# A change to a kernel

A Trainium2 kernel in Tile. Each change is traced through the code before it is run; then its result is given, and at the end why.

## The inputs

From the reference program:

~~~python
D_MODEL = 1024
BATCH = 1
SEQ = 1024
DEPTH = 1
RET_HEADS = 4
RET_DK = 256
RET_DV = 512
RET_CHUNK = 128
RET_QK_W = RET_HEADS * RET_DK
RET_V_W = RET_HEADS * RET_DV
ATT_GROUPS = ((128, 1), (512, 4), (2048, 16))
N_ATT_GROUPS = len(ATT_GROUPS)
ATT_HEADS_PER_GROUP = 4
ATT_HEAD_DIM = 128
ATT_GROUP_W = ATT_HEADS_PER_GROUP * ATT_HEAD_DIM
N_ATT_HEADS = N_ATT_GROUPS * ATT_HEADS_PER_GROUP
REL_BUCKETS = 32
REL_MAX_DIST = 2048
D_FF = 4 * D_MODEL
N_BRANCHES = 2
RMS_EPS = 1e-6
GN_EPS = 1e-5
ROPE_BASE = 10000.0
IN_SIZES = ([RET_QK_W, RET_QK_W, RET_V_W, RET_V_W]
            + [ATT_GROUP_W] * (3 * N_ATT_GROUPS)
            + [D_MODEL] * N_BRANCHES)
IN_COLS = sum(IN_SIZES)
IN_OFFSETS = [sum(IN_SIZES[:i + 1]) for i in range(len(IN_SIZES) - 1)]
kernel_name = "hybrid_retention_dilated_attn_block"
_drawn_inputs = setup_inputs
def setup_inputs(seed: int = 0) -> dict:
    key = jax.random.key(seed)
    ks = jax.random.split(key, 18)
    nrm = jax.random.normal
    f32 = jnp.float32
    return {
        "x": nrm(ks[0], (BATCH, SEQ, D_MODEL), f32),
        "c": nrm(ks[1], (BATCH, D_MODEL), f32),
        "w_ada": nrm(ks[2], (DEPTH, D_MODEL, 6 * D_MODEL), f32) * D_MODEL ** -0.5,
        "b_ada": nrm(ks[3], (DEPTH, 6 * D_MODEL), f32) * 0.02,
        "norm1_g": 1.0 + 0.02 * nrm(ks[4], (DEPTH, D_MODEL), f32),
        "w_in": nrm(ks[5], (DEPTH, D_MODEL, IN_COLS), f32) * D_MODEL ** -0.5,
        "rel_bias": nrm(ks[6], (REL_BUCKETS, N_ATT_HEADS), f32) * 0.5,
        "ret_gn_g": 1.0 + 0.02 * nrm(ks[7], (DEPTH, RET_V_W), f32),
        "ret_gn_b": 0.02 * nrm(ks[8], (DEPTH, RET_V_W), f32),
        "w_ret_out": nrm(ks[9], (DEPTH, RET_V_W, D_MODEL), f32) * RET_V_W ** -0.5,
        "w_att_out": nrm(ks[10], (DEPTH, ATT_GROUP_W, D_MODEL), f32) * ATT_GROUP_W ** -0.5,
        "w_o": nrm(ks[11], (DEPTH, D_MODEL, D_MODEL), f32) * D_MODEL ** -0.5,
        "norm2_g": 1.0 + 0.02 * nrm(ks[12], (DEPTH, D_MODEL), f32),
        "w_ff1": nrm(ks[13], (DEPTH, D_MODEL, D_FF), f32) * D_MODEL ** -0.5,
        "w_ff2": nrm(ks[14], (DEPTH, D_FF, D_MODEL), f32) * D_FF ** -0.5,
        "norm_f_g": 1.0 + 0.02 * nrm(ks[15], (D_MODEL,), f32),
    }
def setup_inputs(seed=0):
    import zlib
    import numpy as np
    out = dict(_drawn_inputs(seed))
    spreads = {}
    factors = {'norm1_g': 5.291,
     'ret_gn_g': 21.418,
     'ret_gn_b': 21.525,
     'norm2_g': 13.749,
     'norm_f_g': 21.063,
     'rel_bias': 14.762}
    for name, (base, spread) in spreads.items():
        noise = np.random.default_rng([zlib.crc32(name.encode()), seed]).standard_normal(out[name].shape)
        drawn = base * np.exp(spread * noise) if base else spread * noise
        out[name] = __import__('jax').numpy.asarray(drawn.astype(out[name].dtype))
    for name, factor in factors.items():
        out[name] = (out[name] * factor).astype(out[name].dtype)
    return out
~~~

## The kernel

This version passes the check below. Parts that the changes do not touch are left out, as marked.

~~~python
import itertools
import math
from contextlib import ExitStack
import numpy as np
import concourse.bass as bass
import concourse.tile as tile
from concourse import mybir
from concourse._compat import with_exitstack
F32 = mybir.dt.float32
F32R = mybir.dt.float32r
AF = mybir.ActivationFunctionType
ALU = mybir.AluOpType
AX = mybir.AxisListType
P = 128
D = 1024
S = 1024
# ... lines 17 to 19 left out
NC = S // C
# ... lines 21 to 43 left out
class Steps:
# ... lines 45 to 48 left out
    def mark(self):
        self.marks.append(sum(len(loads) for loads, _, _ in self.steps))
    def add(self, body, loads=(), manual=False):
        self.steps.append((list(loads), body, manual))
    def run(self, pre):
# ... lines 54 to 69 left out
        def prepare(s, room, only=False):
# ... lines 71 to 73 left out
            while len(results[s]) < len(loads):
# ... lines 75 to 83 left out
                results[s].append(prep(raws.pop(state["used"])))
# ... lines 85 to 87 left out
        for s, (loads, body, manual) in enumerate(self.steps):
# ... lines 89 to 106 left out
def block_kernel(ctx, tc, io, stop=None, dbg=None):
    nc = tc.nc
    ctx.enter_context(tc.manual_schedule())
    def fv(t):
        return t.bitcast(F32)
# ... lines 112 to 156 left out
    def split_w(raw):
        hi = whl.tile([P, 1024], F32R, tag="wh", name=raw.name + "h")
        lo = whl.tile([P, 1024], F32R, tag="wl", name=raw.name + "l")
        nc.scalar.copy(hi, raw)
# ... lines 161 to 163 left out
    def mm3(outs, w, xs, first, last, skip=False):
        wh, wl = w
        for o, (xh, xl) in zip(outs, xs):
            nc.tensor.matmul(o, wl, xh, start=first, stop=False, skip_group_check=skip)
        for o, (xh, xl) in zip(outs, xs):
            nc.tensor.matmul(o, wh, xl, start=False, stop=False, skip_group_check=skip)
        for o, (xh, xl) in zip(outs, xs):
            nc.tensor.matmul(o, wh, xh, start=False, stop=last, skip_group_check=skip)
# ... lines 172 to 175 left out
    BANK = {"11": 0, "12": 0, "s1": 1, "s4": 1, "s2": 2, "s3": 3, "22": 3}
    class Blocks:
# ... lines 178 to 182 left out
        def prep(self, *items):
            for q, n in items:
# ... lines 185 to 198 left out
                nc.scalar.copy(t[:, :512], src)
# ... lines 200 to 207 left out
        def mm(self, q, n, ms=range(4)):
            if self.low and self.low[:2] == (q, n):
                self.flush()
            bank = BANK[n]
            ps = self.ps.setdefault(q, [None] * 4)
            if ps[bank] is None:
                ps[bank] = ps_s(f"{self.name}p{q}{bank}")
            t, kind = self.w[q, n]
            for m in ms:
                mm3([ps[bank]], (t[:, m * P:m * P + P], t[:, 512 + m * P:512 + m * P + P]), [self.x[OPERAND[n], m]],
                    m == 0 and n not in ("12", "s4", "22"), m == 3, True)
            if ms[-1] == 3 and self.kept(kind):
                self.slots.append(kind)
        def post(self, q, n):
            a, d, b, c = self.ps[q]
            if n == "11":
                self.t[q] = self.temps(f"{self.name}t{q}")
                nc.scalar.copy(self.t[q][0], a)
                return
            u, v = self.t[q]
            if n == "s1":
                nc.scalar.copy(v, d)
# ... lines 230 to 244 left out
        def run(self, items, sums, before=lambda q, n: None, after=lambda q, n: None, ahead=()):
            items_ahead = lambda i: i + 1 < len(items) and items[i + 1][1] in ahead
            for i, (q, n) in enumerate(items):
# ... lines 248 to 263 left out
    hh = [hpool.tile([P, S], F32R, name=f"hh{k}") for k in range(NK)]
    hl = [hpool.tile([P, S], F32R, name=f"hl{k}") for k in range(NK)]
# ... lines 266 to 269 left out
    cs = right0.tile([P, 2, S], F32, name="cossin")
# ... lines 271 to 286 left out
    def rstd_rows(acc, name, pool, meanwhile=None):
        nb = acc.shape[1] // P
        ss = ps_s(name + "ss")
        for b in range(nb):
# ... lines 291 to 293 left out
        return rstd_of(ss[:, :nb], name, pool)
    def rstd_of(ss, name, pool):
        nb = ss.shape[1]
        rs = pool.tile([P, 8], F32, tag="rs", bufs=2, name=name + "rs")
        nc.vector.tensor_scalar(rs[:, :nb], ss, 1.0 / D, RMS_EPS, op0=ALU.mult, op1=ALU.add)
        nc.gpsimd.tensor_tensor(rs[:, :nb], rs[:, :nb], mhalf[:, :nb], op=ALU.pow)
        return rs
    def rstd_bcast(rs, b0, nb, name):
        rb = ps_s(name + "rb")
        for b in range(nb):
            nc.tensor.matmul(rb[:, b * P:(b + 1) * P], rs[:, b0 + b:b0 + b + 1].to_broadcast([P, P]),
                             ident, start=True, stop=True)
        return rb[:, :nb * P]
# ... lines 307 to 354 left out
    def bias_rows(g):
        ps = ps_s(f"pb{g}")[:12, :384]
        nc.tensor.matmul(ps, rel[:33], bias_cut(onehot, g)[:33], start=True, stop=True)
        r = bias_cut(rows, g)[:12]
        nc.scalar.copy(r, ps)
    def bias_out(g):
        for a in range(4):
            src = brow_d[g][4 * g + a:4 * g + a + 1]
            nc.sync.dma_start(bias_d[g][a], src.to_broadcast([P, 384]))
    def mod1(k, parts=(SC1, SH1)):
        for i in parts:
# ... lines 366 to 381 left out
    def h1_scale(k, j=None):
        ts = slice(0, S) if j is None else slice(512 * j, 512 * j + 512)
# ... lines 384 to 386 left out
        nc.scalar.activation(hh[k][:, ts], t, AF.Identity, bias=mods[:, SH1 + k:SH1 + k + 1])
# ... lines 388 to 390 left out
    def proj_mm(ps, w, ks=range(NK), order=range(NK)):
        outs = ps if isinstance(ps, list) else [ps[:, 0, :], ps[:, 1, :]]
        for i in ks:
            mm3(outs, wk(w, order[i]), hx[order[i]], i == 0, i == NK - 1)
# ... lines 395 to 398 left out
    def at(gen, n, call):
        for i, _ in enumerate(gen):
# ... lines 401 to 406 left out
    def weave(main, n, fill, m, lag=0, rest=True):
        done = 0
        for i, _ in enumerate(main):
# ... lines 410 to 415 left out
    R = {}
    def open_ret():
        x_ctx.close()
        R["p"] = ret_ctx.enter_context(tc.tile_pool(name="ret", bufs=1, reuse_waits="tile"))
# ... lines 420 to 425 left out
    R_SMALL = {"sm": ([P, C], F32, 1), "kh": ([P, 2, P], F32R, 1), "kl": ([P, 2, P], F32R, 1), "smh": ([P, C], F32R, 2),
# ... lines 427 to 430 left out
        shape, dt, bufs = R_SMALL[n]
# ... lines 432 to 465 left out
    def gn_signs():
        for i, v in enumerate((VC_GNG, VC_GNB)):
# ... lines 468 to 475 left out
    qk_d = [dram.tile([P, 4, S], F32, name=f"qkd{h}") for h in range(H)]
# ... lines 477 to 498 left out
    def jit_qk(i):
# ... lines 500 to 505 left out
        nc.scalar.copy(t[:, 0], src)
        nc.gpsimd.tensor_sub(t[:, 1], src, fv(t[:, 0]))
        hd["j", i] = t
    def s_kt(i):
# ... lines 510 to 513 left out
        ps = ps_s(f"sT{h}{c}")
        for i in range(2):
            nc.tensor.matmul(ps[:, :2 * C], t[:, 0, 2 + i, :], t[:, :, i, :], start=i == 0, stop=False,
                             skip_group_check=True)
            nc.tensor.matmul(ps[:, :C], t[:, 1, 2 + i, :], t[:, 0, i, :], start=False, stop=i == 1,
                             skip_group_check=True)
# ... lines 520 to 524 left out
    def s_halves(g):
        h, c = divmod(g, NC)
        ps, pk = hd.pop(("sk", g))
        if pk is not None:
            kd = ct[:, CS_KDEC + h:CS_KDEC + h + 1]
            kh, kl = (r_small(n, f"{h}{c}") for n in ("kh", "kl"))
            nc.scalar.mul(kh, pk, kd)
            nc.vector.scalar_tensor_tensor(flat(kl), flat(pk), kd, fv(flat(kh)), op0=ALU.mult, op1=ALU.subtract)
            hd["k", g] = (kh, kl)
        sm, smh, sml = (r_small(n, f"{h}{c}") for n in ("sm", "smh", "sml"))
        nc.scalar.copy(sm, ps[:, :C])
# ... lines 536 to 538 left out
        def rest():
            nc.scalar.copy(smh, sm)
            return lambda: nc.vector.tensor_sub(sml, sm, fv(smh))
        return rest
    def on_T(h, c):
        po = ps_s(f"oT{h}{c}", (P, 4, P))
        on = hd["o", h, c]
        if c == 0:
            hd["on", h] = [etile(f"on{h}{e}") for e in range(4)]
        for e in range(4):
            nc.tensor.transpose(po[:, e, :], on[:, e * P:(e + 1) * P], ident)
        for e in range(4):
            nc.scalar.copy(hd["on", h][e][:, c * C:(c + 1) * C], po[:, e, :])
    def u_scaled(h, e):
        i, t = h * 4 + e, hd["on", h][e]
        for hf in range(2):
            neg = 16 if hf == i % 2 else 0
            b = t[:, 512 * hf:512 * hf + 512]
            nc.scalar.activation(b, b, AF.Identity, scale=gnv[0][:, neg + i:neg + i + 1],
                                 bias=gnv[1][:, neg + i:neg + i + 1])
# ... lines 559 to 566 left out
    def norm_bias(g):
        h, c = divmod(g, NC)
        _, ba, gr = hd["o", h, c]
        nb = R["p"].tile([P, 1], F32, tag="nb", bufs=2, name=f"nb{h}{c}")
        nc.vector.scalar_tensor_tensor(nb, ba[:, 0:1], -1.0, gr, op0=ALU.mult, op1=ALU.mult)
        hd["nb"] = nb
    def normed(g):
        h, c = divmod(g, NC)
        po, _, gr = hd["o", h, c]
        nb = hd.pop("nb")
        on = R["p"].tile([P, DV], F32, tag="on", bufs=2, name=f"onm{h}{c}")
        nc.scalar.activation(on, po, AF.Identity, scale=gr, bias=nb)
# ... lines 579 to 582 left out
    def chunk(h, c, ahead, w=None):
# ... lines 584 to 605 left out
        ks = ((0, 1, 2, 3), (4, 5), (6,), (7,))[c] if g < 4 else range(2 * (c % 4), 2 * (c % 4) + 2)
        early = int(c % 4 > 0)
        gated = h > 0 and 1 < c < 6
        def gates(ks):
            proj_mm(hd["rgp"], hd["rgw"], ks, (1, 3, 5, 7, 0, 2, 4, 6))
        if g == 0:
            gates(ks[:1])
            s_kt(0)
            s_halves(0)()()
            gates(ks[1:2])
# ... lines 616 to 619 left out
        vh, vl = hd["v", g][:, 0], hd["v", g][:, 1]
        st, sh, sl = R["state"], R["sh"], R["sl"]
        if c < NC - 1:
            kh, kl = hd["k", g]
            kv = ps_mm(f"kv{h}{c}")
            for i in range(2):
                mm3([kv[:, i]], (kh[:, i, :], kl[:, i, :]), [(vh, vl)], True, True)
        gates(ks[:early])
# ... lines 628 to 639 left out
        if c > 0:
            t = hd["j", g]
            for i in range(2):
                mm3([po], (t[:, 0, i, :], t[:, 1, i, :]), [(sh[:, i, :], sl[:, i, :])], i == 0, False)
        mm3([po], hd["s", g], [(vh, vl)], c == 0, True)
        if c < NC - 1:
            nc.scalar.copy(flat(sh), flat(kv if c == 0 else st))
# ... lines 647 to 650 left out
        if c % 4 == 0:
            gates(ks[early if g else 2:])
        if g > 1:
            on_T(*divmod(g - 2, NC))
        if c % 4:
            gates(ks[early:])
# ... lines 657 to 679 left out
    va_d = [dram.tile([S, 512], F32, name=f"vad{g}") for g in range(3)]
    aq_d = {(p, g, a): dram.tile([P, S], F32, name=f"aqd{p}{g}{a}") for p in range(2) for g in range(3) for a in range(2)}
    h12_d = [dram.tile([P, 2, 512], F32, name=f"h12d{m}") for m in range(4)]
    av = {}
    def av_k(g, k, w):
# ... lines 685 to 687 left out
        if g == 0:
            parts = ((hh, 0), (hl, 0), (hh, 1)) if k == 0 else ((hh, 1), (hh, 0), (hl, 0))
            groups = (parts[:1], parts[1:2], parts[2:]) if k == 0 else (parts[:2], parts[2:])
        else:
            parts = ((hh, 1), (hh, 0), (hl, 0))
            groups = (parts,)
        for group in groups:
            for c in range(NC):
                for x, j in group:
                    nc.tensor.matmul(av[g][c], x[k][:, c * C:(c + 1) * C], w[j][:, ws], start=k == 0 and (x, j) == parts[0],
                                     stop=k == NK - 1 and (x, j) == parts[2], skip_group_check=True)
        for c in range(NC) if k == NK - 1 else ():
# ... lines 700 to 702 left out
            nc.scalar.copy(o, av[g][c])
            nc.sync.dma_start(va_d[g][c * C:(c + 1) * C], o)
    def split_first(raw):
        hi = whl.tile([P, 1024], F32R, tag="wh", name=raw.name + "h")
        lo = whl.tile([P, 1024], F32R, tag="wl", name=raw.name + "l")
        nc.scalar.copy(hi, raw)
        first["lows"].append(lambda: nc.vector.tensor_sub(lo, raw, fv(hi)))
        return hi, lo
    split_first.weight = True
    def av_first(kk):
        def body(ahead, w):
            for k in (2 * kk, 2 * kk + 1):
                if k == 0:
                    for j, rb in enumerate(first["rb"]):
                        nc.scalar.copy(rb1[:, 512 * j:512 * j + 512], rb)
# ... lines 718 to 763 left out
    def sums_of_h(name):
        low = None
        for m in range(4):
# ... lines 767 to 788 left out
            nc.scalar.copy(hi, r)
            low = lo, r, hi
        nc.vector.tensor_sub(low[0], low[1], fv(low[2]))
    AB = {}
# ... lines 793 to 806 left out
        nc.gpsimd.dma_start(t, avb_src(blk, j), accum_op=ALU.add)
# ... lines 808 to 822 left out
        if j is not None and ABSEQ[m] in ("s1", "s2", "s4"):
# ... lines 824 to 826 left out
        hi, lo = avb_tile(n, "h", f"abh{n}"), avb_tile(n, "l", f"abl{n}")
        nc.scalar.activation(hi, raw, AF.Copy, scale=sign)
# ... lines 829 to 833 left out
        if j is not None and ABSEQ[m] in ("s1", "s2"):
            avb_sum(j, {"s1": "s2", "s2": "s4"}[ABSEQ[m]])
    def avb_mm(i, m):
        n = ABSEQ[i]
        x, _, bank = VPLAN[n]
# ... lines 839 to 844 left out
        for p in range(4):
            if m == 0 and i > 0:
                avb_post(i - 1, p)
            if new and m == 0:
                AB["ps", bank, p] = ps_s(f"av{bank}{p}")
            xh, xl = (z[:, p * P:p * P + P] for z in XA[x, m])
            mm3([AB["ps", bank, p]], (xh, xl), [(wh, wl)], new and m == 0, m == 3, True)
    def avb_post(i, p):
        n = ABSEQ[i]
        ps = AB["ps", VPLAN[n][2], p]
        if n == "11":
            AB["r", p] = x4(f"abr{p}")
        r1, r2 = (AB["r", p][:, 512 * j:512 * j + 512] for j in range(2))
        if n in ("11", "s2"):
            nc.scalar.copy(r1, ps)
# ... lines 860 to 863 left out
        if n == "12":
            nc.vector.tensor_add(r2, r1, ps)
# ... lines 866 to 869 left out
        else:
            nc.vector.tensor_add(r1, r1, ps)
        blk = {"12": "11", "s4": "12", "s3": "22", "22": "21"}[n]
        c = p + 4 * (int(blk[1]) - 1)
        nc.sync.dma_start(va_d[int(blk[0])][c * C:(c + 1) * C], r1 if n == "s4" else r2)
# ... lines 875 to 910 left out
        pair = PAIRS[q]
# ... lines 912 to 928 left out
        pair = PAIRS[q]
# ... lines 930 to 969 left out
    srg_d = [[dram.tile([P, S], F32, name=f"srgd{h}{i}") for i in range(2)] for h in range(H)]
    gate_d = [dram.tile([P, S], F32, name=f"gated{i}") for i in range(16)]
    BA = Blocks("qa", XA, ["x"] * 4 + ["wh", "wl"] * 3, lambda kind: True, a_place, a_two, a_temps, a_out)
    def queries_keys(ahead):
# ... lines 974 to 984 left out
        def after(q, n):
# ... lines 986 to 998 left out
            if n == ORDER[-1] and PAIRS[q][0] == "r":
                while turns:
                    drain(turns.pop())
                turns.append(rotate(q))
# ... lines 1003 to 1011 left out
    VPLAN = {"11": ("11", 1, "a"), "12": ("21", 1, "b"), "s1": ("t1", 1, "c"), "s2": ("t2", -1, "a"),
             "s3": ("t3", -1, "a"), "22": ("t4", -1, "a"), "s4": ("22", 1, "c")}
    VSEQ = [(hp, n) for hp in range(2) for n in VPLAN]
    V = {"post": []}
# ... lines 1016 to 1024 left out
        lo, hi, sign = V["w", i, j], v_place(i, "h", j), float(VPLAN[VSEQ[i][1]][1])
        nc.scalar.activation(hi, fv(lo), AF.Copy, scale=sign)
# ... lines 1027 to 1029 left out
        lo, hi, sign = V.pop(("low", i, j))
# ... lines 1031 to 1034 left out
    def v_mm(i, p):
        hp, n = VSEQ[i]
        x, _, bank = VPLAN[n]
        new = n in ("11", "12", "s1")
        if new:
            V["ps", bank, p] = ps_s(f"v{bank}{hp}{p}")
        for m in range(4):
            xh, xl = (t[:, p * P:p * P + P] for t in XA[x, m])
            wh, wl = (t[:, 512 * (m % 2):512 * (m % 2) + 512] for t in V["w", i, m // 2])
            mm3([V["ps", bank, p]], (xh, xl), [(wh, wl)], new and m == 0, m == 3, True)
    def v_post(i, p):
        hp, n = VSEQ[i]
        ps = V["ps", VPLAN[n][2], p]
        if n == "11":
            V["r", p] = x4(f"vr{hp}{p}", F32R)
        r1, r2 = (fv(V["r", p])[:, 512 * j:512 * j + 512] for j in range(2))
        if n in ("11", "s2"):
            nc.scalar.copy(r1, ps)
# ... lines 1053 to 1064 left out
        else:
            src, dst = {"12": (r1, r1), "s3": (r2, r2), "s4": (r1, r2)}[n]
            (nc.vector.tensor_sub if n == "s3" else nc.vector.tensor_add)(dst, src, ps)
            nc.scalar.copy(t[:, 0], dst)
            nc.vector.tensor_sub(t[:, 1], dst, fv(t[:, 0]))
        blk = {"12": "11", "s4": "12", "s3": "22", "22": "21"}[n]
# ... lines 1071 to 1086 left out
    def values(ahead):
        last = len(VSEQ) - 1
        for i, (hp, n) in enumerate(VSEQ):
            if i + 2 <= last:
                v_load(i + 2)
            for p in range(4):
# ... lines 1093 to 1096 left out
                V["post"].append((i, pp))
# ... lines 1098 to 1135 left out
            steps.add((lambda h, c: lambda ahead, *w: chunk(h, c, ahead, *w))(h, c),
                      [wsplit(w) for w in r_loads.get((h, c), ())], manual=True)
            if h == 0 and c == 2:
                steps.mark()
    A = {"later": []}
    att_ctx = ExitStack()
    right_ctx = ExitStack()
    def open_att():
        ret_ctx.close()
        r0.close()
# ... lines 1146 to 1152 stand in the diff
            return (t[:, 0:128], 1) if blk == 0 else (t[:, 128 + 256 * (blk - 1):128 + 256 * blk], 2)
        if g == 1:
            r, n = blk // 2, blk % 2
            return (t[:, 384 * r:384 * r + 128], 1) if n == 0 else (t[:, 384 * r + 128:384 * r + 384], 2)
        return t[:, 128 * blk:128 * (blk + 1)], 1
    def tok(g, blk):
        return slice(128 * blk, 128 * blk + 128)
    def keys(g, blk):
        if g == 0 and blk > 0 or g == 1 and blk % 2 == 1:
            return slice(128 * (blk - 1), 128 * (blk + 1))
        return tok(g, blk)
    def by_blocks(ps, g):
        v = flat(ps)
        if g == 1:
            return v.rearrange("p (n i r) -> p r n i", n=2, r=4)
        if g == 2:
            return v.rearrange("p (i r) -> p r i", r=8)
        return v
    def shaped(t, g):
        if g == 1:
            return t.rearrange("p (r n i) -> p r n i", r=4, n=2)
        if g == 2:
            return t.rearrange("p (r i) -> p r i", r=8)
# ... lines 1176 to 1183 stand in the diff
        A["bias"] = bt
        for g in range(3):
            for a in range(2):
                src = bias_d[g][2 * pair + a]
                if g < 2:
                    dst = bt[:, 512 * g + 256 * a:512 * g + 256 * a + 256]
                    off, w = 127, 256
                else:
                    dst = bt[:, 1024 + 128 * a:1024 + 128 * a + 128]
                    off, w = 255, 128
                ap = bass.AP(tensor=src.tensor, offset=src.offset + off, ap=[[383, 128], [1, w]])
                nc.sync.dma_start(dst, ap)
    def bias_of(g, a, full):
        bt = A["bias"]
        if g < 2:
            b = bt[:, 512 * g + 256 * a:512 * g + 256 * a + 256]
            return b if full else b[:, 128:256]
# ... lines 1201 to 1248 stand in the diff
        if g == 0:
            nc.vector.reduce_max(st[:, g, 0:1, a], t[:, 0:128], axis=AX.X)
            nc.vector.reduce_max(st[:, g, 1:8, a], t[:, 128:].rearrange("p (b x) -> p b x", b=7), axis=AX.X)
        elif g == 1:
            tv = t.rearrange("p (r x) -> p r x", r=4)
            sv = st[:, g].rearrange("p (r n) x -> p r n x", n=2)
            nc.vector.reduce_max(sv[:, :, 0, a], tv[:, :, 0:128], axis=AX.X)
            nc.vector.reduce_max(sv[:, :, 1, a], tv[:, :, 128:384], axis=AX.X)
        else:
            nc.vector.reduce_max(st[:, g, :, a], t.rearrange("p (b x) -> p b x", b=8), axis=AX.X)
        ng = p.tile([P, 8], F32, tag="ng", bufs=2, name=f"ng{pair}{g}{a}")
        nc.vector.tensor_scalar_mul(ng, st[:, g, :, a], -1.0)
        for blk in range(8):
            v = pslice(g, t, blk)[0]
            nc.scalar.activation(v, v, AF.Exp, bias=ng[:, blk:blk + 1], accum_out=st[:, g, blk, 2 + a:3 + a])
    def v_rows(pair, g, j):
        t = va_d[g]
        if g == 0:
            o, ap = 512 * j, [[512, P], [128 * 512, 4], [1, 256]]
        elif g == 1:
            o, ap = 512 * j, [[4 * 512, P], [512, 4], [1, 256]]
# ... lines 1270 to 1287 stand in the diff
    def v_split(pair, g, j):
        vs_high(pair, g, j)
        vs_low(g, j)
    def vblk(g, blk, a, i):
        j, b = (blk % 2, blk // 2) if g == 1 else (blk // 4, blk % 4)
        t = A["v", g, j][i]
        o = b * 256 + a * 128
        return t[:, o:o + 128]
    def natural(t, g, x):
        if g == 0:
            ap = [[x, P], [P * x, 8], [1, x]]
# ... lines 1299 to 1305 left out
    def stats_out(pair, g):
        if g == 1:
            A["stn"] = A["p"].tile([P, 3, 8, 4], F32, tag="stn", name=f"stn{pair}")
        d = dram.tile([S, 4], F32, name=f"std{pair}{g}")
        nc.sync.dma_start(natural(d, g, 4), blocks(A["st"][:, g], g))
        A["later"].append((A["stn"][:, g], natural(d, 0, 4)))
# ... lines 1312 to 1314 left out
    def weights(pair):
# ... lines 1316 to 1337 left out
        ds = [dram.tile([S, 2], F32, name=f"wtd{pair}{g}") for g in (1, 2)]
        for g in (1, 2):
            nc.sync.dma_start(natural(ds[g - 1], 0, 2), wt[:, g])
        for g in (1, 2):
            A["later"].append((blocks(wg[:, g - 1], g), natural(ds[g - 1], g, 2)))
            A["w", g] = wg[:, g - 1]
    def pscale(g, a):
        t, w = A["P", g, a], A["w", g]
        for blk in range(8):
            v = pslice(g, t, blk)[0]
# ... lines 1348 to 1357 left out
    def pv_tr(pair, g, a, bank):
        p, t = A["p"], A["P", g, a]
        pt = ps_s(f"pt{pair}{g}{a}{bank[0]}")
        for i, (q, half, k) in enumerate(bank):
            nc.tensor.transpose(pt[:, i * 128:(i + 1) * 128], pslice(g, t, q)[0][:, half * 128:half * 128 + 128], ident)
        n = len(bank) * 128
        ph = p.tile([P, 512], F32R, tag="pth", bufs=3, name=f"pth{pair}{g}{a}{bank[0]}")
        pl = p.tile([P, 512], F32R, tag="ptl", bufs=3, name=f"ptl{pair}{g}{a}{bank[0]}")
        nc.scalar.copy(ph[:, :n], pt[:, :n])
        nc.vector.tensor_sub(pl[:, :n], pt[:, :n], fv(ph[:, :n]))
        return ph, pl
    def pv_mm(pair, g, a, bank, pt, accs):
        ph, pl = pt
        runs = []
        for i, (q, half, k) in enumerate(bank):
            if runs and runs[-1][2] == k and q == runs[-1][1] + runs[-1][3] and q % 4 != 0:
                runs[-1][3] += 1
            else:
                runs.append([i, q, k, 1])
        for i, q, k, n in runs:
# ... lines 1378 to 1384 left out
            nc.tensor.matmul(o, v[1], ph[:, cs], start=first, stop=False, skip_group_check=True)
            nc.tensor.matmul(o, v[0], pl[:, cs], start=False, stop=False, skip_group_check=True)
            nc.tensor.matmul(o, v[0], ph[:, cs], start=False, stop=True, skip_group_check=True)
    def pv_end(pair, g, a, acc, hf):
        sumt = A["P", 0, a][:, :1024]
        if g == 0:
            nc.scalar.copy(sumt[:, 512 * hf:512 * hf + 512], acc)
# ... lines 1392 to 1395 left out
        if g == 2 and hf == 1:
            h = 2 * pair + a
            ah = A["r1"].tile([P, S], F32R, tag="att", bufs=8, name=f"ah{h}")
            al = A["r1"].tile([P, S], F32R, tag="att", bufs=8, name=f"al{h}")
            nc.scalar.copy(ah, sumt)
            nc.vector.tensor_sub(al, sumt, fv(ah))
            A["att", h] = (ah, al)
    PV = [(g, a, i) for g in range(3) for a in range(2) for i in range(len(PT[g]))]
    def pv_stream(pair):
# ... lines 1405 to 1412 left out
        for k, (g, a, i) in enumerate(PV):
            if k + 2 < len(PV) and PV[k + 2][2] == 0:
                pscale(*PV[k + 2][:2])
            queue.append((g, a, i, pv_tr(pair, g, a, PT[g][i])))
# ... lines 1417 to 1424 left out
    def weave_pv(main, n, pair, parts, ahead, last=None):
        first = A.get(("at", pair), 0)
        if first == 0:
            A["pv", pair] = pv_stream(pair)
            A["calls"] = pv_calls(pair)
        calls = A["calls"]
        calls["ahead"], calls["last"] = ahead, last or (lambda: None)
        A["at", pair] = first + parts
        lead = 2 if first == 0 else 1
        done = 0
        for y in range(parts):
            next(A["pv", pair])
            while done < n and done * (parts - lead - 1) <= (y - lead) * n:
                next(main, None)
                done += 1
            for call in calls.get(first + y, ()):
                call()
        drain(main)
        if first + parts == NPV:
            drain(A["pv", pair])
    def pv_calls(pair):
        calls = {1: [later_loads], 3: [lambda: gate_out(pair, 0)], 5: [lambda: gate_out(pair, 1)]}
        for g, y in ((1, 12), (2, 24)):
            for j in range(2):
                calls[y + 3 * j] = [lambda g=g, j=j: v_split(pair, g, j)]
        for y in (9, 20, 35) if pair == 0 else (9, 22):
            calls[y] = [lambda: calls["ahead"](3)]
        calls[NPV - 2] = [lambda: calls["last"]()]
        return calls
    def gate_out(pair, n):
        i = COVER[pair][n]
        t, src = A["gate", n]
        nc.scalar.activation(t, src, AF.Sigmoid)
        nc.sync.dma_start(gate_d[i], t)
    combos = [(g, a) for g in (1, 2, 0) for a in range(2)]
    def att_step(pair, i):
        g, a = combos[i]
        def body(*args):
            ps = ps_mm(f"ak{pair}{i}")
            gen = proj_gen(ps, hd.pop("w") if i == pair == 0 else args[-1])
            if i == len(combos) - 2:
                v_fetch(pair, 0)
# ... lines 1467 to 1488 left out
                banks_sc()
            else:
                k_split(pair, g, a, ps)
            if i > 0:
                scores_end(pair, *last)
                if last[1] == 1:
                    stats_out(pair, last[0])
        return body
    def cover_step(pair, n):
        i = COVER[pair][n]
        def body(*args):
            if n == 2:
                banks_pv((("mm", "ac2", "ac3", "s", "ac0", "ac1"), ("ac0", "ac1", "s", "ac2", "ac3", "mm"))[pair])
                v_fetch(pair, 2)
            ps = ps_mm(f"gate0{i}")
            gen = proj_gen(ps, args[-1])
            if n == 0:
                v_fetch(pair, 1)
                weave(gen, 6, scores_gen(pair, *combos[-1]), len(SB[0]), lag=2, rest=False)
                drain(gen)
# ... lines 1509 to 1515 stand in the diff
                weights(pair)
# ... lines 1517 to 1523 stand in the diff
                weave_pv(gen, NK, pair, 20 if pair else (16, 14)[n - 2], args[0])
                t = A["r1"].tile([P, S], F32, tag="att", bufs=8, name=f"g0{i}s")
                nc.scalar.activation(t, flat(ps), AF.Sigmoid)
                nc.sync.dma_start(gate_d[i], t)
        return body
    for pair in range(2):
        for i, (g, a) in enumerate(combos):
            steps.add(att_step(pair, i),
                      ([] if i == pair == 0 else [wsplit(io["w_ak"][g * 4 + 2 * pair + a])]) +
                      ([(aq_d[pair, *combos[i - 1]], q_prep(pair, *combos[i - 1]))] if i > 0 else []),
# ... lines 1534 to 1540 left out
    def gate_step(ahead, w):
        ps = ps_mm("gate9")
# ... lines 1543 to 1545 left out
        G["p"] = gate_ctx.enter_context(tc.tile_pool(name="gates", bufs=1, side="right", reuse_waits="tile"))
        t = G["p"].tile([P, S], F32, tag="g1", bufs=8, name="g11")
# ... lines 1548 to 1552 left out
    def gate_load(b, j):
        G[b, j] = G["p"].tile([P, S], F32, tag=f"g{b}", bufs=8, name=f"g{b}{j}")
# ... lines 1555 to 1566 left out
    def k4_mm(ps, w, f, xs, ks=range(4)):
        for k in ks:
            mm3(ps if isinstance(ps, list) else [ps[:, 0, :], ps[:, 1, :]], wk(w, 4 * f + k), xs[k], k == 0, k == 3)
    def att_out_step(j):
        def body(w):
            xs = [halves(*A["att", h]) for h in range(4)]
# ... lines 1573 to 1593 left out
    RPLAN = {"11": ("11", -1, "a"), "s1": ("t1", 1, "c"), "s2": ("t2", 1, "a"), "s4": ("22", 1, "c"),
# ... lines 1595 to 1610 left out
    def r_low(*now):
        Q["last"].append(now)
# ... lines 1613 to 1631 left out
    def r_place(i, part, s):
        name = f"rw{part}{i}{s}"
        if i == 0:
            return G["p"].tile([P, 1024], F32R, tag="g0", bufs=8, name=name)
        if i % 3 == 1:
            return whl.tile([P, 1024], F32R, tag="w" + part, name=name)
        return A["r1"].tile([P, 1024], F32R, tag="att", bufs=8, name=name)
    def r_w(i, s):
        lo, hi = Q["w", i, s], r_place(i, "h", s)
        nc.scalar.copy(hi, fv(lo))
        r_low(lo, hi, 1.0)
        Q["w", i, s] = hi, lo
    def r_mm(i, p):
        n, c = RSEQ[i]
        bank = RPLAN[n][2]
        new = n in ("11", "s1", "12") and c == 0
        if new and bank != "c":
            Q["ps", bank, p] = ps_s(f"ro{bank}{p}")
        hi, lo = Q["w", i, p // 2]
        for m in range(4):
            k = slice(512 * (p % 2) + m * P, 512 * (p % 2) + m * P + P)
            mm3([Q["ps", bank, p]], (hi[:, k], lo[:, k]), [Q["x", i, m]], new and m == 0, m == 3, True)
    def r_post(n, p):
        ps = Q["ps", RPLAN[n][2], p]
        if n == "11":
            Q["r", 2 * p] = G["p"].tile([P, S], F32, tag="g0", bufs=8, name=f"ret{2 * p}")
        if n == "s1":
            Q["r", 2 * p + 1] = G["p"].tile([P, S], F32, tag="g0", bufs=8, name=f"ret{2 * p + 1}")
# ... lines 1660 to 1665 left out
        if n in ("11", "s1", "s2"):
            nc.scalar.copy(dst, ps)
# ... lines 1668 to 1681 left out
            nc.vector.scalar_tensor_tensor(ga, Q["ps", "a", p], -1.0, ga, op0=ALU.mult, op1=ALU.mult)
# ... lines 1683 to 1687 left out
    def r_split(blk, p):
        i, hf = 2 * p + int(blk[0]) - 1, int(blk[1]) - 1
        m = G[1, i][:, 512 * hf:512 * hf + 512]
        if blk == "21":
            t = A["r1"].tile([P, S], F32R, tag="att", bufs=8, name=f"m{i}{hf}")
# ... lines 1693 to 1695 left out
        nc.scalar.copy(hi, m)
# ... lines 1697 to 1699 left out
    def ret_out(ahead):
# ... lines 1701 to 1703 left out
        for i, (n, c) in enumerate(RSEQ):
# ... lines 1705 to 1711 left out
            for p in range(4):
# ... lines 1713 to 1715 left out
                if c == 1:
                    Q["post"].append((n, p))
# ... lines 1718 to 1742 left out
    def x1_load(f, src=None):
        t = G["p"].tile([P, S], F32, tag="g0", bufs=8, name=f"x1{'r' if src else ''}_{f}")
# ... lines 1745 to 1756 left out
    def wo_step(hf, f):
        def body(w):
# ... lines 1759 to 1769 left out
            ks = (0, 2, 4, 6, 1, 3, 5, 7)
            for k in ks:
                mm3([ps], wk(w, k), [G["m", k, hf]], k == 0, k == 7)
# ... lines 1773 to 1783 left out
    x1_d = [dram.tile([P, S], F32, name=f"x1d{f}") for f in range(8)]
# ... lines 1785 to 1788 left out
    def h2_first(ks):
# ... lines 1790 to 1792 left out
        for k in ks:
# ... lines 1794 to 1796 left out
            nc.scalar.activation(hi, t, AF.Identity, bias=mods[:, SH2 + k:SH2 + k + 1])
# ... lines 1798 to 1801 left out
        if ks[-1] == NK - 1:
# ... lines 1803 to 1810 left out
    a_d = {t: dram.tile([P, S], F32, name=f"ad{t}") for t in range(8 * NS, 2 * NQ)}
    xs_d = [dram.tile([P, 7, 4, 512], F32, name=f"xsd{c}") for c in range(NS)]
    def w1_load(q, part):
# ... lines 1814 to 1817 left out
        else:
            t = G["p"].tile([P, 1024], F32, tag="g0", bufs=8, name=f"w1r{q}{part}")
        nc.sync.dma_start(t, io["w_ff1"][2 * q + part - 1])
        BF.raw[q, part] = t
    def f_place(kind, name):
        if kind[:3] == "att":
            return A["r1"].tile([P, 1024], F32R, tag="att", bufs=8, name=name)
# ... lines 1825 to 1832 left out
    def f_out(q, n, x, y=None):
        if ("out", q) not in M:
            M["out", q] = [G["p"].tile([P, S], F32, tag="g0", bufs=8, name=f"a{2 * q + i}") for i in range(2)]
# ... lines 1836 to 1851 left out
    def a_sums(q, part):
        e, o = M["out", q]
        r = A["r1"].tile([P, 2, 512], F32, tag="att", bufs=8, name=f"as{q}{part}")
# ... lines 1855 to 1863 left out
    BF = Blocks("f", X, ["g1"] * 4 + ["att*"] * 4 + ["att"] * 2 + ["att*"] * 2 + ["wh", "wl"] * 3,
                lambda kind: kind in ("att", "wh", "wl"), f_place, f_sums, f_temps, f_out)
    def x_split(name, m, src, pool, tag, bufs, k=None):
# ... lines 1867 to 1872 left out
        if k is None:
            nc.scalar.copy(hi, src)
            return lambda: nc.vector.tensor_sub(lo, src, fv(hi))
        sh = mods[:, SH2 + k:SH2 + k + 1]
        nc.scalar.activation(hi, src, AF.Identity, bias=sh)
        return lambda: nc.vector.scalar_tensor_tensor(lo, src, sh, fv(hi), op0=ALU.add, op1=ALU.subtract)
    def ff1(ahead):
# ... lines 1880 to 1931 left out
        def t4(m):
# ... lines 1933 to 1935 left out
            return x_split("t4", m, t, A["r1"], "att", 8)
# ... lines 1937 to 1970 left out
        late.update({(q + 1, n): (q, part) for q in range(2, 4 * NS) for part, n in enumerate(("11", "s1"))})
# ... lines 1972 to 1983 left out
    PLAN = {"11": (0, "a", "11", 1), "s1": (3, "c", "22", -1), "s2": (4, "a", "12", 1), "s4": (2, "c", "12", 1),
            "s3": (5, "a", "22", -1), "12": (1, "b", "11", 1), "22": (6, "a", "21", -1)}
    SEQ = [(c, n) for c in range(NS) for n in PLAN]
    RAWS = [dict(zip(("11", "21", "22", "12"), t)) for t in
# ... lines 1988 to 1990 left out
    def b_tiles(name):
        return (G["p"].tile([P, S], F32R, tag="g1", bufs=8, name=name + "h"),
                A["r1"].tile([P, S], F32R, tag="att", bufs=8, name=name + "l"))
# ... lines 1994 to 2003 left out
    def b_split(hi, lo, src):
        nc.scalar.copy(hi, src)
        b_flush()
        B["low"].append((lo, src, hi))
    def b_load(i):
        for j in range(2):
# ... lines 2010 to 2014 left out
            lo = A["r1"].tile([P, S], F32R, tag="att", bufs=8, name=f"b{i}{j}l")
            nc.sync.dma_start(fv(lo), src)
            B["x", i, j] = lo
    def b_x(i, j):
        lo = B["x", i, j]
        hi = G["p"].tile([P, S], F32R, tag="g1", bufs=8, name=f"b{i}{j}h")
# ... lines 2021 to 2039 left out
        hi, lo = mh(f"w2h{i}{p}"), mh(f"w2l{i}{p}")
        b_split(hi, lo, src)
        B["w", i, p] = hi, lo
    def b_mm(i, p):
        c, n = SEQ[i]
        bank = PLAN[n][1]
        if n in ("11", "s1", "12"):
            B["ps", bank, p] = ps_s(f"f2{bank}{i}{p}")
        ps, (wh, wl) = B["ps", bank, p], B["w", i, p]
        for m in range(4):
            mm3([ps], (wh[:, m * P:m * P + P], wl[:, m * P:m * P + P]), [B["x", i, m // 2][m % 2]],
                m == 0 and n in ("11", "s1", "12"), m == 3, True)
    def b_post(i, p):
        _, bank, (r, t), sign = PLAN[SEQ[i][1]]
# ... lines 2054 to 2056 left out
        nc.vector.scalar_tensor_tensor(x, B["ps", bank, p], g, x, op0=ALU.mult, op1=ALU.add)
# ... lines 2058 to 2076 left out
    def ff2_blocks(ahead):
        for i, (c, n) in enumerate(SEQ):
# ... lines 2079 to 2090 left out
            for p in range(4):
# ... lines 2092 to 2098 left out
                B["post"].append((i, p))
# ... lines 2100 to 2104 left out
    def a_prep(t):
        def prep(raw):
            hi, lo = b_tiles(f"a{t}")
            nc.scalar.copy(hi, raw)
# ... lines 2109 to 2124 left out
    def last_prep(j):
        def prep(raw):
            for f in range(2):
                src = raw[:, 512 * f:512 * f + 512]
                hi, lo = mh(f"wlh{j}{f}"), mh(f"wll{j}{f}")
                nc.scalar.copy(hi, src)
# ... lines 2131 to 2133 left out
    def ff2_last(r, j):
        t0, n = RUNS[r]
        hs = slice(t0, t0 + n)
        def body():
            for i in (2 * j, 2 * j + 1):
                ps = ps_s(f"f2l{r}{i}")[:, :n]
                for k in range(4):
                    hi, lo = M["a", nff - 4 + k]
                    mm3([ps], wk(WL[i], k), [(hi[:, hs], lo[:, hs])], k == 0, k == 3)
# ... lines 2143 to 2229 left out
def _constants():
# ... lines 2231 to 2233 left out
    ang = inv[:, None] * np.arange(S, dtype=f)[None, :]
# ... lines 2235 to 2253 left out
    for g, (win, dil) in enumerate(GROUPS):
# ... lines 2255 to 2261 left out
def pack(x, c, w_ada, b_ada, norm1_g, w_in, rel_bias, ret_gn_g, ret_gn_b,
         w_ret_out, w_att_out, w_o, norm2_g, w_ff1, w_ff2, norm_f_g):
    A = np.asarray
    w = A(w_in)[0]
    att = w[:, 6144:10752].reshape(1024, 3, 3, 512)
    rg = w[:, 4096:6144].reshape(1024, 4, 512)
    gates = lambda js: np.concatenate([w[:, 10752 + P * j:10752 + P * j + P] for j in js], axis=1)
    a = {
        "xT": np.ascontiguousarray(A(x)[0].T).reshape(NK, P, S),
# ... lines 2271 to 2282 left out
        "w_aq": _pairs(att[:, :, 0].reshape(1024, 1536)),
        "w_ak": _cols(att[:, :, 1].reshape(1024, 1536)),
        "w_av": _vcols(att[:, :, 2].reshape(1024, 1536), 512),
        "w_gate": _cols(gates(i for c in COVER for i in c)),
        "w_gate2": _pairs(gates(GATES)),
# ... lines 2288 to 2296 left out
def kernel(**inputs):
# ... lines 2298 to 2305 left out
    io["out"] = nc.dram_tensor("out_0_dram", (NK, P, S), F32, kind="ExternalOutput").ap()
# ... lines 2307 to 2309 left out
    out = r.results[0]["out_0_dram"].reshape(D, S)
    return np.ascontiguousarray(out.T).reshape(1, S, D)
~~~

## The check

Each version is built for the chip and then run in the instruction-level simulator with its race detector on. The run must end, and the outputs must be finite and agree with the reference within bounds. A version can fail by a data race, a semaphore race, a deadlock, NaN or inf, wrong values, a read of memory that it has not written, or a refusal by the build. The simulator fills memory that was never written with NaN and refuses most reads of bytes that still belong to an earlier tile. Tile gives a tile its slot at its first write; tiles of one tag take their slots in the order in which the code first writes them, while other ready work may be reordered; a deadlock over slots is found when the kernel is built.

## Change 1, to the kernel above

~~~diff
--- before.py
+++ after.py
@@ -1146,7 +1146,7 @@
         A["r1"] = right_ctx.enter_context(tc.tile_pool(name="right1", bufs=1, side="right", reuse_waits="tile"))
         A["p"] = att_ctx.enter_context(tc.tile_pool(name="att", bufs=1, reuse_waits="tile"))
     def ring(name, dt=F32R):
-        return A["p"].tile([P, 1024], dt, tag="ring", bufs=8, name=name)
+        return A["p"].tile([P, 2, 1024], dt, tag="ring", bufs=4, name=name)
     GW = (1920, 1536, 1024)
     def pslice(g, t, blk):
         if g == 0:
@@ -1176,8 +1176,8 @@
         return t
     SB = {
         0: [[1, 2], [3, 4], [5, 6], [7, 0]],
-        1: [[1, 3], [5, 7], [0, 2, 4, 6]],
-        2: [[0, 1, 2, 3], [4, 5, 6, 7]],
+        1: [[1, 3], [5, 7], [0, 2], [4, 6]],
+        2: [[0, 1], [2, 3], [4, 5], [6, 7]],
     }
     def bias_load(pair):
         bt = A["p"].tile([P, 1280], F32, tag="bias", name=f"bias{pair}")
@@ -1201,48 +1201,52 @@
         return bt[:, 1024 + 128 * a:1024 + 128 * a + 128]
     def q_prep(pair, g, a):
         def prep(raw):
-            hi, lo = ring(f"qh{pair}{g}{a}"), ring(f"ql{pair}{g}{a}")
+            t = ring(f"q{pair}{g}{a}")
+            hi, lo = t[:, 0], t[:, 1]
             nc.scalar.mul(hi, raw, QSCALE)
             nc.vector.scalar_tensor_tensor(lo, raw, QSCALE, fv(hi), op0=ALU.mult, op1=ALU.subtract)
             A["q", g, a] = (hi, lo)
         return prep
     def k_split(pair, g, a, ps):
-        hi, lo = ring(f"kh{pair}{g}{a}"), ring(f"kl{pair}{g}{a}")
+        t = ring(f"k{pair}{g}{a}")
+        hi, lo = t[:, 0], t[:, 1]
         src, h_, l_ = by_blocks(ps, g), shaped(hi, g), shaped(lo, g)
         nc.scalar.copy(h_, src)
         nc.vector.tensor_sub(l_, src, fv(h_))
-        A["k", g, a] = (hi, lo)
+        A["k", g, a] = t
     def scores_gen(pair, g, a):
         p = A["p"]
-        (qh, ql), (kh, kl) = A["q", g, a], A["k", g, a]
+        (qh, ql), kt = A["q", g, a], A["k", g, a]
         t = p.tile([P, GW[g]], F32, tag=f"P{g}", bufs=2, name=f"P{pair}{g}{a}")
         A["P", g, a] = t
         for bank in SB[g]:
             ps = ps_s(f"sc{pair}{g}{a}{bank[0]}")
-            col = 0
-            cols = []
-            for blk in bank:
-                n = pslice(g, t, blk)[1] * 128
-                mm3([ps[:, col:col + n]], (qh[:, tok(g, blk)], ql[:, tok(g, blk)]),
-                    [(kh[:, keys(g, blk)], kl[:, keys(g, blk)])], True, True)
-                cols.append((col, n))
-                col += n
-            n = cols[0][1]
-            if all(x[1] == n for x in cols):
+            widths = [pslice(g, t, blk)[1] * 128 for blk in bank]
+            for i, (blk, n) in enumerate(zip(bank, widths)):
+                o, qs, ks = ps[:, 256 * i:256 * i + 256], tok(g, blk), keys(g, blk)
+                if n == 256:
+                    mm3([o], (qh[:, qs], ql[:, qs]), [(kt[:, 0, ks], kt[:, 1, ks])], True, True)
+                else:
+                    nc.tensor.matmul(o, qh[:, qs], kt[:, :, ks], start=True, stop=False, skip_group_check=True)
+                    nc.tensor.matmul(o[:, :128], ql[:, qs], kt[:, 0, ks], start=False, stop=True, skip_group_check=True)
+            n = widths[0]
+            if widths[1] == n:
                 if g == 0:
-                    b0 = bank[0]
-                    out = t[:, 128 + 256 * (b0 - 1):128 + 256 * (b0 + 1)].rearrange("p (b x) -> p b x", b=2)
+                    out = t[:, 256 * bank[0] - 128:256 * bank[0] + 384].rearrange("p (b x) -> p b x", b=2)
                 elif g == 1:
                     r0_, o = bank[0] // 2, 128 * (bank[0] % 2)
-                    out = t.rearrange("p (r x) -> p r x", r=4)[:, r0_:r0_ + len(bank), o:o + n]
+                    out = t.rearrange("p (r x) -> p r x", r=4)[:, r0_:r0_ + 2, o:o + n]
                 else:
-                    out = t[:, 128 * bank[0]:128 * (bank[0] + 4)].rearrange("p (b x) -> p b x", b=4)
-                nb = len(bank)
-                nc.vector.tensor_add(out, ps[:, :col].rearrange("p (b x) -> p b x", b=nb),
-                                     bias_of(g, a, n == 256)[:, None, :].to_broadcast([P, nb, n]))
+                    out = t[:, 128 * bank[0]:128 * bank[0] + 256].rearrange("p (b x) -> p b x", b=2)
+                parts = [(out, ps.rearrange("p (b x) -> p b x", b=2),
+                          bias_of(g, a, n == 256)[:, None, :].to_broadcast([P, 2, n]), n)]
             else:
-                for blk, (c0, n) in zip(bank, cols):
-                    nc.vector.tensor_add(pslice(g, t, blk)[0], ps[:, c0:c0 + n], bias_of(g, a, n == 256))
+                parts = [(pslice(g, t, blk)[0], ps[:, 256 * i:256 * i + 256], bias_of(g, a, n == 256), n)
+                         for i, (blk, n) in enumerate(zip(bank, widths))]
+            for out, v, bias, n in parts:
+                nc.vector.tensor_add(out, v[..., :n], bias)
+                if n == 128:
+                    nc.vector.tensor_add(out, out, v[..., 128:])
             yield
     def scores_end(pair, g, a):
         p, t, st = A["p"], A["P", g, a], A["st"]
@@ -1270,18 +1274,20 @@
         else:
             o, ap = 4 * j, [[8 * 512, P], [512, 4], [1, 256]]
         return bass.AP(tensor=t.tensor, offset=t.offset + 512 * o + 256 * pair, ap=ap)
-    def v_tile(pair, g, j, n):
-        if g == 0:
-            return A["r1"].tile([P, S], F32R, tag="att", bufs=8, name=f"{n}{pair}{g}{j}")
-        return ring(f"{n}{pair}{g}{j}")
     def v_fetch(pair, g):
         for j in range(2):
-            lo = A["l", g, j] = v_tile(pair, g, j, "vl")
-            nc.sync.dma_start(fv(lo).rearrange("p (a b) -> p a b", a=4), v_rows(pair, g, j))
+            if g == 0:
+                A["v", g, j] = [A["r1"].tile([P, S], F32R, tag="att", bufs=8, name=f"vl{pair}{g}{j}")]
+            else:
+                t = ring(f"v{pair}{g}{j}")
+                A["v", g, j] = t[:, 0], t[:, 1]
+            nc.sync.dma_start(fv(A["v", g, j][-1]).rearrange("p (a b) -> p a b", a=4), v_rows(pair, g, j))
     def vs_high(pair, g, j):
-        hi = v_tile(pair, g, j, "vh")
-        nc.scalar.copy(hi, fv(A["l", g, j]))
-        A["v", g, j] = (hi, A["l", g, j])
+        if g == 0:
+            hi = A["r1"].tile([P, S], F32R, tag="att", bufs=8, name=f"vh{pair}{g}{j}")
+            A["v", g, j].insert(0, hi)
+        hi, lo = A["v", g, j]
+        nc.scalar.copy(hi, fv(lo))
     def vs_low(g, j):
         hi, lo = A["v", g, j]
         nc.vector.tensor_sub(lo, fv(lo), fv(hi))
@@ -1509,7 +1515,8 @@
                 later_loads()
                 for j in range(2):
                     vs_high(pair, 0, j)
-                t = ring(f"g0{i}s", F32)
+                A["gates"] = ring(f"g0{i}s", F32)
+                t = A["gates"][:, 0]
                 nc.scalar.copy(t, flat(ps))
                 A["gate", 0] = t, t
                 scores_end(pair, *combos[-1])
@@ -1517,7 +1524,7 @@
                 pscale(0, 0)
             elif n == 1:
                 drain(gen)
-                t = ring(f"g0{i}s", F32)
+                t = A["gates"][:, 1]
                 nc.vector.tensor_copy(t, flat(ps))
                 A["gate", 1] = t, t
             else:
~~~

### Trace

1. The hunks in order.
   - `ring`: tag "ring" goes from 8 slots of [P, 1024] to 4 slots of [P, 2, 1024].
   - `SB`: groups 1 and 2 now use two blocks per PSUM bank (4 banks each, formerly 3 and 2).
   - `q_prep`, `k_split`: one ring tile holds high and low halves. `A["k"]` now stores the tile.
   - `scores_gen`: blocks sit at 256-column places. 128-wide blocks use two matmuls and two vector adds.
   - `v_tile` removed. For groups 1 and 2, `v_fetch` takes a whole pair tile and `vs_high` fills its first half.
   - `cover_step`: the two gate tiles become halves of one ring tile, `A["gates"]`.

2. Space of the ring. Before, 8 × 4096 bytes; now 4 × 8192 bytes: 32768 per partition either way. Closed.

3. Arithmetic of a 128-wide block. `nc.tensor.matmul(o, qh[:, qs], kt[:, :, ks], start=True, ...)` writes qh·kh into columns 0–127 and qh·kl into 128–255. The second matmul adds ql·kh onto `o[:, :128]`. The adds sum the first half with the bias, then the second half: the same three products as `mm3`. Does the [P, 2, 128] moving operand fit a flat 256-column output? `s_kt` does this with `t[:, :, i, :]` into `ps[:, :2 * C]`, also 256 columns, and likewise stops only the first half. The form is legal.

4. Does the second block's `start=True` harm the first block in its bank? The Trainium skill's PSUM page says that `first_mm` clears the bits of the bank but not the data. Block 0's group is complete by then, since matmuls complete in program order (TensorE page). Nothing more accumulates onto columns 0–255, so the sums survive. In bank [7, 0] of group 0 the order is `mm3` on columns 0–255, then the pair on 256–511. Safe.

5. Output views. Group 0, bank [5, 6]: `256*5-128 = 1152` to 1664, which is `pslice` 5 (1152–1408) and 6 (1408–1664). Bank [1, 2] starts at 128. Group 1, bank [4, 6]: r 2 and 3, columns 0–128; bank [1, 3]: r 0 and 1, columns 128–384. Group 2, bank [6, 7]: 768–1024, the end of the tile. In [7, 0] the widths differ, so two parts are added singly. Each vector add has one PSUM input: first PSUM and bias, then SBUF `out` and PSUM. Indices close.

6. More banks per combination: is a PSUM slot held too long? Each bank's matmuls and adds are issued in one trip before `yield`, so its readers precede the next allocation of the tag. The weave counts in `att_step` are in lines left out; `cover_step` uses `len(SB[0])`, still 4.

7. Ring occupancy, attention steps. For one pair the order is roughly q0, k0, q1, k1, … q5, k5, two halves per tile. In step i the scores of combination i−1 use q(i−1), k(i−1) while k(i) is made. Three or four tiles are live, as before in pairs. This much fits.

8. Cover step 0. `v_fetch(pair, 1)` first writes v10 and v11, through DMA into `t[:, 1]`. Formerly that took two slots of 4 KiB; now it takes two of 8 KiB, the hi halves reserved early. Live: k5, q5, v10, v11, all four slots. After the scores of the last combination, `A["gates"] = ring(...)` is first written by `nc.scalar.copy(t, flat(ps))`. It needs k5 or q5 released. Their reading matmuls were issued in the weave before, so it proceeds. Live now: v10, v11, gates, one free slot.

9. Cover step 1. `t = A["gates"][:, 1]` is written by `nc.vector.tensor_copy`. No new slot; one remains free.

10. Cover step 2 begins with `v_fetch(pair, 2)`, before `weave_pv`. It first writes v20 (fourth slot), then v21, a fifth live tile. Which of the others has been released in code order at that point?
    - v10 and v11: read by `vs_high` at calls y = 12 and 15 of `weave_pv`, and by the group 1 products after that. Not released.
    - gates: read by `gate_out(pair, 0)` at y = 3 and `gate_out(pair, 1)` at y = 5. Not released.
    - v20: read from y = 24 on. Not released.

    Five tiles stand against `bufs=4`. Formerly the same moment held vl10, vl11, two gates, vl20, vl21: 6 slots of 8, with vh10 and vh11 filling the last two at y = 12 and 15.

11. Could v21 simply wait for the gates? Its DMA is issued by `nc.sync.dma_start` in `v_fetch`. The gates tile is released after `nc.scalar.activation(t, src, AF.Sigmoid)` and `nc.sync.dma_start(gate_d[i], t)` in `gate_out`. That store stands on the same sync queue, behind the v21 load. With `tc.manual_schedule()` in force at the head of `block_kernel`, the written order is the queue order. The load of v21 waits for the slot of gates; that slot waits for the store behind the load. The other candidates do not help: v10 and v11 are released only after the group 1 products, whose weights `later_loads` brings at y = 1 on the same sync queue, behind the v21 load, and the group 2 products need v21 itself.

12. Is there an escape? Only if the scheduler moves the gate stores ahead of the blocked load. Nothing in v21 feeds `gate_out`, so a freely reordering schedule could do so. The manual schedule argues against it, but its exact rule is not printed. In `cover_step`, `weave_pv` is called only in the `else` branch, for n of 2 and above, and the lines of the n == 1 branch are all printed, so no earlier `gate_out` exists.

13. Remaining places. In group 0, `A["v", g, j]` is a one-element list, `[-1]` is lo, and `insert(0, hi)` gives (hi, lo), as `vs_low` unpacks. In groups 1 and 2 hi is written by `vs_high` before any product. Gate halves are both written before `gate_out`. No unwritten read shows.

14. Forecast. The arithmetic, views and PSUM use hold up. The ring is short by one slot at `v_fetch(pair, 2)` in cover step 2 of pair 0: v10, v11, gates, v20 and v21 against four. With the load and the releasing store in one queue in that order, the wait closes into a cycle, which the build would report as a deadlock over slots. The remaining doubt is whether the stores may be reordered ahead.

Verdict before the run: it deadlocks (chance of passing: 21 in 100).

### Result

The version deadlocked.

~~~text
DeadlockException: Deadlock detected!
Tile v021_8909 (needed by I-8910, InstDMACopy from kernel.py::1284) is waiting for a slot of tag 'ring' of pool 'att' (bufs=4); all of that tag's slots are held by g00s_8799, v010_8709, v011_8711, v020_8907.
If the tiles on a line above must be live at the same time, raise bufs= for their tag or give some of them another tag.
  line 2314, in kernel: with tile.TileContext(nc) as tc:
~~~

## Trying a fix

Step 10 found it: v021 is the fifth tile against bufs=4, with g00s, v010, v011 and v020 as holders. The repair has to issue `v_fetch(pair, 2)` after both `gate_out` calls, at y = 7, well before `v_split` of group 2 at 24. That adds no slot.

~~~diff
--- before.py
+++ after.py
@@ -1450,5 +1450,6 @@
             drain(A["pv", pair])
     def pv_calls(pair):
-        calls = {1: [later_loads], 3: [lambda: gate_out(pair, 0)], 5: [lambda: gate_out(pair, 1)]}
+        calls = {1: [later_loads], 3: [lambda: gate_out(pair, 0)], 5: [lambda: gate_out(pair, 1)],
+                 7: [lambda: v_fetch(pair, 2)]}
         for g, y in ((1, 12), (2, 24)):
             for j in range(2):
@@ -1506,5 +1507,4 @@
             if n == 2:
                 banks_pv((("mm", "ac2", "ac3", "s", "ac0", "ac1"), ("ac0", "ac1", "s", "ac2", "ac3", "mm"))[pair])
-                v_fetch(pair, 2)
             ps = ps_mm(f"gate0{i}")
             gen = proj_gen(ps, args[-1])
~~~

At y = 7 both gate stores precede the v021 load in the sync queue, so v020 takes the free slot and v021 the gates' slot. All four slots then stay full until the group 1 products end. The risk is a q tile prepared for pair 1 by `calls["ahead"](3)` at y = 20, before that release; the rule for it is left out. At y = 35 two slots should be free, so passing is likely. Chance of passing: 77 in 100.

The patched version passed the check.

The pass confirms that at y = 7 of the pv parts a slot can be had for each group 2 tile, and that nothing prepared at y = 20 causes a deadlock; the risk feared there rested on left-out lines. It does not show which tiles are live at y = 35, and the patched version was not run on a chip. The patch cures the fault and keeps the paired tiles. It gives up the early start of the group 2 loads.

## Why change 1 failed

The rule that decides is that a tag has `bufs` slots and that a tile written first while all are held waits for the last use of one of them; the message states the holders and the limit. If every such last use is written behind the waiting load in the same queue, or needs work that is, under `tc.manual_schedule()`, no slot comes free. Before the change, eight single slots protected `v_fetch(pair, 2)`: six were in use there, and the high halves took theirs only at their splits.

On a chip. The build stops while the instructions are being ordered, so no program exists and nothing reaches a chip.

The trace in hindsight. The forecast was right, and step 10 decided it: its five live tiles against `bufs=4` are those of the message, and its recount of the older kernel, 6 of 8 slots at `v_fetch(pair, 2)`, holds. Its remark that vh10 and vh11 filled the last two slots leaves out the gates: their last uses are written at y = 3 and y = 5, so six tiles, not eight, are live after y = 15. Step 12's "Is there an escape?" stayed open because the rule of the manual schedule is not printed; the result settles it, since no gate store was moved ahead. Step 11's queue order names a likely cycle, of which the message shows only the holders. The pass of the patched version agrees with step 10: the same slots suffice once the load is written after both `gate_out` calls. Step 6 leaned on left-out lines of `att_step`, and step 7 partly so: its "roughly" order of k and q tiles is a guess, though the build got past those tiles.

To carry over. When a change lowers `bufs` or makes a tile hold its slot for longer, as pairing two tiles does, count the live tiles at each first write, and place each releasing read, such as `gate_out`, against that write in code order.
